# A change to a kernel

A Trainium2 kernel in raw Bass. Each change is traced through the code before it is run; then its result is given, and at the end why.

## The inputs

From the reference program:

~~~python
D_MODEL = 1024
BATCH = 1
SEQ = 512
DEPTH = 1
SB_HEADS = 16
SB_HEAD_DIM = 64
SB_WIDTH = SB_HEADS * SB_HEAD_DIM
RET_HEADS = 4
RET_QK_DIM = 256
RET_V_DIM = 2 * RET_QK_DIM
RET_QK_WIDTH = RET_HEADS * RET_QK_DIM
RET_V_WIDTH = RET_HEADS * RET_V_DIM
N_BRANCH = 2
BLOCK = 128
D_FF = -(-8 * D_MODEL // (3 * 256)) * 256
ROPE_BASE = 10000.0
EPS = 1e-6
N_MOD = 6
IN_SPLITS = (SB_WIDTH, 2 * SB_WIDTH, 3 * SB_WIDTH,
             3 * SB_WIDTH + RET_QK_WIDTH,
             3 * SB_WIDTH + 2 * RET_QK_WIDTH,
             3 * SB_WIDTH + 2 * RET_QK_WIDTH + RET_V_WIDTH,
             3 * SB_WIDTH + 2 * RET_QK_WIDTH + 2 * RET_V_WIDTH)
IN_WIDTH = 3 * SB_WIDTH + 2 * RET_QK_WIDTH + 2 * RET_V_WIDTH + N_BRANCH * D_MODEL
MEM_LEN = 256
MIX_WIDTH = D_MODEL
GDN_HEADS = 4
GDN_HEAD_DIM = 128
GDN_WIDTH = GDN_HEADS * GDN_HEAD_DIM
CFM_WIDTH = MIX_WIDTH - GDN_WIDTH
GDN_SHORT_CONV = 4
CHUNK = 64
CFM_KERNEL = 31
XATTN_HEADS = 4
D_FF_2 = 2816
FFN_CONV = 3
def setup_inputs(seed=0):
    out = dict(first_inputs(seed))
    for name, value in second_inputs(seed + 1).items():
        if name != "x":
            out[name + "_2"] = value
    return out
def setup_inputs(seed=0):
    import zlib
    import numpy as np
    out = dict(_drawn_inputs(seed))
    spreads = {}
    factors = {'g_norm1': 3.233,
     'b_branch': 8.0,
     'g_norm2': 3.221,
     'cfm_ln_b_2': 4.643,
     'ffn_conv_b_2': 3.966,
     'cfm_dw_b_2': 2.728}
    for name, (base, spread) in spreads.items():
        noise = np.random.default_rng([zlib.crc32(name.encode()), seed]).standard_normal(out[name].shape)
        drawn = base * np.exp(spread * noise) if base else spread * noise
        out[name] = jnp.asarray(drawn.astype(out[name].dtype))
    for name, factor in factors.items():
        out[name] = (out[name] * factor).astype(out[name].dtype)
    return out
~~~

## The kernel

This version passes the check below. Parts that the changes do not touch are left out, as marked.

~~~python
from contextlib import ExitStack, contextmanager
import numpy as np
import concourse.bass as bass
from concourse import mybir
F32 = mybir.dt.float32
F32R = mybir.dt.float32r
BF16 = mybir.dt.bfloat16
ALU = mybir.AluOpType
ACT = mybir.ActivationFunctionType
AX = mybir.AxisListType
P = 128
D = 1024
KT = D // P
T = 512
NB = T // P
# ... lines 16 to 21 left out
RET_H = 4
RET_QT = 2
RET_VT = 4
D_FF = 2816
FT = D_FF // P
# ... lines 27 to 60 left out
    def own(self, ins):
        ins.then_inc(self.sem, 1)
        self.at = self.at + 1
        self.eng.wait_ge(self.sem, self.at.val())
    def next(self, n=1):
        self.at = self.at + n
        self.eng.wait_ge(self.sem, self.at.val())
# ... lines 68 to 70 left out
def loop(eng, n, counts):
    start = [c.at.c for c, _ in counts]
    with eng.Fori(0, n) as i:
        for (c, per), s in zip(counts, start):
            c.at = At(s, i, per)
        yield i
        for (c, per), s in zip(counts, start):
            assert c.at.c == s + per, (str(c.sem), c.at.c - s, per)
    for (c, per), s in zip(counts, start):
        c.at = At(s + n * per)
# ... lines 81 to 129 left out
def build_program(nc, dram):
    ctx = ExitStack()
    with ctx:
# ... lines 133 to 141 left out
        def fixed(name, shape, dt=F32):
            return put(name, shape, dt)[0]
        raw = [fixed(f"raw{s}", (P, UNIT)) for s in range(RING)]
        w_hi = [fixed(f"w_hi{s}", (P, UNIT), F32R) for s in range(RING)]
        w_lo = [fixed(f"w_lo{s}", (P, UNIT), F32R) for s in range(RING)]
        resid = fixed("resid", (P, KT, T))
        x_at = at[0]
        x_hi = fixed("x_hi", (P, KT, T), F32R)
        x_lo = fixed("x_lo", (P, KT, T), F32R)
        cols = fixed("cols", (P, N_COLS))
        small = fixed("small", (P, N_SMALL))
        mod = fixed("mod", (P, N_MOD * KT))
        gain1 = fixed("gain1", (P, KT))
        gain2 = fixed("gain2", (P, KT))
        c_act = fixed("c_act", (P, KT))
        eps = fixed("eps", (P, 2))
        two_sums = fixed("two_sums", (P, KT + 1))
        nega = fixed("nega", (P, 1))
        negtri_r = fixed("negtri_r", (P, P), F32R)
        negone_r = fixed("negone_r", (P, P), F32R)
        ident_b = fixed("ident_b", (P, P), BF16)
# ... lines 163 to 169 stand in the diff
        sqacc = fixed("sqacc", (P, T))
        sqt = fixed("sqt", (P, T))
        tn = fixed("tn", (P, 2, T))
# ... lines 173 to 186 left out
        (osb_hi, osb_lo, v_sb, gates, *pairbufs), _ = overlay(
            over, ("osb_hi", (P, PAIRS, T), F32R), ("osb_lo", (P, PAIRS, T), F32R),
            ("v_sb", (P, NB, D), F32), ("gates", (P, PAIRS, T), F32),
# ... lines 190 to 237 left out
        ht2 = sqt
# ... lines 239 to 241 left out
        aux = ctx.enter_context(nc.psum_tensor("aux", [P, 6 * T], F32))
        rs = aux[:, 5 * T:6 * T]
# ... lines 244 to 254 left out
        S = {n: sem(n) for n in (
            "dve_step", "act_step", "pool_step",
# ... lines 257 to 263 stand in the diff
            "gate_ready", "msb_ready", "qk_rot", "rv_ready", "rsc_done", "rsc_ready", "oraw_ready",
# ... lines 265 to 281 left out
        def _(sp_):
            def load(u):
                s = u.slot(RING)
                if u.i is not None or u.c >= RING:
                    sp_.wait_ge(lo_ready, (u + (1 - RING)).val())
                if u.i is None:
                    src = dram["weights"][u.c]
                else:
                    src = dram["weights"][bass.ds(u.val(), 1), :, :].rearrange("a p n -> (a p) n")
                sp_.dma_start(raw[s][:], src).then_inc(raw_loaded[s], 16)
# ... lines 292 to 294 left out
            for n in range(16):
                if n >= 4:
                    sp_.wait_ge(S["ada_used"], n - 3)
# ... lines 298 to 310 left out
            with sp_.Fori(0, RET_H) as i:
                for j in range(16):
                    if 6 <= j < 14:
                        n = At(2 * KT + j - 6, i, 8)
                        sp_.wait_ge(S["ada_used"], n.val())
                        sp_.dma_start(ada1[:], dram["ada"][bass.ds(n.val(), 1), :, :]
                                      .rearrange("a p n -> (a p) n")).then_inc(S["ada1_loaded"], 16)
# ... lines 318 to 332 left out
        def _(pool):
            step = Count(pool, S["pool_step"])
            rsq, used = Count(pool, S["rsq_ready"]), Count(pool, S["rsq_used"])
            def add_square(k):
# ... lines 337 to 339 left out
                if k == KT - 1:
                    pool.sem_inc(S["sq_ready"], 1)
# ... lines 342 to 389 left out
        def _(act):
            step = Count(act, S["act_step"])
            own = {n: Count(act, S[n]) for n in S}
            def f(out, in_, func=ACT.Copy, **kw):
                return nc.scalar.activation(out, in_, func, **kw)
            def split_hi(u):
                if u.i is None and u.c >= NU:
# ... lines 397 to 399 left out
                if u.i is None and U0["gdn_in"] + 25 <= u.c < U0["gdn_in"] + 28:
                    act.wait_ge(unit_used, (u + (1 - RING)).val())
                    nc.scalar.sem_inc(hi_ready, 1)
                    return
# ... lines 404 to 412 stand in the diff
            def norm_hi(shift):
                for k in range(KT):
                    own["normed"].next()
                    own["norm_hi"].own(f(x_hi[:, k, :], tn[:, k % 2, :], ACT.Identity,
                                         bias=mod[:, shift * KT + k:shift * KT + k + 1]))
            def square_tile(k):
                if k >= 3:
                    own["rsq_used"].next()
                own["rsq_ready"].own(f(tn[:, k % 2, :] if k else sqacc[:], resid[:, k, :], ACT.Square))
            def last_square(src, u):
                act.wait_ge(unit_used, u)
                own["last_sq"].own(f(sqt[:], src, ACT.Square))
            def scaled_tile(k, gain):
                own["res_ready"].next()
                own["norm_hi"].own(f(x_hi[:, k, :], resid[:, k, :], scale=gain[:, k:k + 1]))
                if k >= 3:
                    own["rsq_used"].next()
                own["rsq_ready"].own(f(aux[:, (2 + k % 2) * T:(3 + k % 2) * T] if k else sqacc[:], resid[:, k, :], ACT.Square))
                if k == KT - 1:
                    own["rsq_used"].next(2)
# ... lines 433 to 435 left out
            for k in range(KT):
# ... lines 437 to 442 stand in the diff
            norm_hi(0)
# ... lines 444 to 450 left out
            nc.scalar.preload_act_table_set("natural_log_exp_and_others")
            u, t = At(U0["sb_qk"]), At(0)
            def qk_tile(u, t, dst, scale):
                split_hi(u + AHEAD)
                act.wait_ge(unit_used, (u + 1).val())
                own["qk_hi_ready"].own(f(dst[:], bank(t), scale=scale))
            qk_tile(u, At(0), qt_hi, SC)
            qk_tile(u + 1, At(1), kt_hi, 1.0)
            def pair(p):
                u, t = At(U0["sb_qk"] + 2 + 3 * p), At(2 if p == 0 else 1 + 4 * p)
                def exp(h):
                    own["z_ready"].next()
                    step.own(f(sp[h][:], aux[:, 3 * T * h:3 * T * h + TRI], ACT.Abs))
                    step.own(f(sp[h][:], sp[h][:], ACT.Exp, scale=-1.0))
# ... lines 465 to 491 left out
                step.own(f(gates[:, p, :], bank(t), ACT.Identity, bias=cols[:, C0["b_branch"] + p:C0["b_branch"] + p + 1]))
# ... lines 493 to 495 left out
            for n in range(PAIRS):
                own["gate_ready"].own(f(gates[:, n, :], gates[:, n, :], ACT.Sigmoid))
                if n == 0:
                    own["tile_done"].next()
# ... lines 500 to 506 stand in the diff
                    split_hi(u0 + j + AHEAD)
                act.wait_ge(unit_used, (u0 + 8).val())
                for b in range(NB):
                    own["rv_ready"].own(f(rv[:, b, :], aux[:, (2 + b) * T:(3 + b) * T]))
                def gate(e):
                    split_hi(u0 + 8 + e + AHEAD)
                    act.wait_ge(unit_used, (u0 + 8 + e + 1).val())
                    own["gate_ready"].own(f(gate_t[:, e % 2, :], bank(At(e)), ACT.Silu))
# ... lines 515 to 520 left out
                for e in range(RET_VT):
                    own["tile_done"].next()
                    own["oraw_ready"].own(f(oraw[:, e, :], bank(At(e))))
                    nc.scalar.sem_inc(acc_free[e % 2], 1)
# ... lines 525 to 531 stand in the diff
                own["tile_done"].skip(4)
                for j in range(4):
                    split_hi(u0 + 12 + j + AHEAD)
            with loop(act, 2, [(own["gate_ready"], 4), (own["merged_f"], 4), (own["merged_hi"], 4)]) as i:
                for n in range(4):
# ... lines 537 to 539 left out
                    own["gate_ready"].own(f(gate_t[:, n % 2, :], bank(At(n)), ACT.Sigmoid,
                                            bias=cols[:, bass.ds(i * 4 + (C0["b_branch"] + KT + n), 1)]))
                    nc.scalar.sem_inc(acc_free[n % 2], 1)
# ... lines 543 to 548 stand in the diff
            root(1.0 / D)
            norm_hi(3)
            with loop(act, FT // 2, [(own["gate_ready"], 2), (own["hidden_f"], 2), (own["hidden_hi"], 2)]) as i:
                for n in range(2):
# ... lines 553 to 555 left out
                    own["gate_ready"].own(f(gate_t[:, n, :], bank(t), ACT.Silu))
# ... lines 557 to 562 left out
            for j in range(24):
                split_hi(At(U0["ff_out"] + j + AHEAD))
                if j == 8:
                    own["nega_ready"].own(f(nega[0:GDN_H, 0:1], cols[0:GDN_H, C0["a_log"]:C0["a_log"] + 1], ACT.Exp))
                    nc.scalar.preload_act_table_set("natural_log_exp_and_others")
                if j in next_hi:
                    k = next_hi[j]
                    own["res_ready"].next()
                    own["norm_hi"].own(f(x_hi[:, k, :], resid[:, k, :], scale=gain1[:, k:k + 1]))
            f(sqt[:], resid[:, KT - 1, :], ACT.Square).then_inc(S["sq_ready"], 1)
# ... lines 573 to 583 left out
            def cfm_taps(m):
                for _ in range(min(m, len(taps))):
# ... lines 586 to 589 left out
                    if j == 0:
                        own["tap_ready"].own(f(cfy[:, n, :], x, ACT.Identity, scale=w,
                                               bias=cols[:, C0["cfm_b"] + n:C0["cfm_b"] + n + 1]))
# ... lines 593 to 616 left out
            def decays(c):
                own["gc_masked"].next()
                for h in range(GDN_H):
                    ins = f(dect[:, c, h * P:(h + 1) * P], aux[:, c * T + h * P:c * T + (h + 1) * P], ACT.Exp,
                            bias=ngc[:, c * 4 + h:c * 4 + h + 1])
# ... lines 622 to 730 left out
            roots(aux[:, 4 * T:4 * T + MEM], 1.0 / D, aux[:, 4 * T:4 * T + MEM], own["memroot_ready"])
# ... lines 732 to 738 left out
            root(1.0 / D)
# ... lines 740 to 747 left out
            for half in range(2):
                for j in range(4):
                    split_hi(At(U0["kv"] + 8 + 4 * half + j + AHEAD))
# ... lines 751 to 757 stand in the diff
                    own["vm_ready"].own(f(vm[:, b, half * T:(half + 1) * T], aux[:, bk * T:(bk + 1) * T]))
            XSC = (KT // XH * P) ** -0.5
            def exps(h):
                own["xmax_ready"].next()
                for t in range(NB):
                    ins = f(px[:, h % 2, t, :], aux[:, (h % 2) * 2 * T + t * MEM:(h % 2) * 2 * T + (t + 1) * MEM], ACT.Exp,
                            scale=XSC, bias=xcols[:, h % 2, 0, t:t + 1], accum_out=xcols[:, h % 2, 1, t:t + 1])
# ... lines 765 to 796 left out
            root(1.0 / D)
            for k in range(KT):
                own["res_ready"].next()
                own["norm_hi"].own(f(x_hi[:, k, :], resid[:, k, :], scale=norm_g[4][:, k:k + 1]))
# ... lines 801 to 807 stand in the diff
                own["scaled"].next()
                w = cols[:, bass.ds(n * CONV_F + (C0["ff_conv"] + CONV_F - 1), 1)]
                b = cols[:, bass.ds(n + C0["ff_conv_b"], 1)]
                own["conv0_ready"].own(f(tn[:, m, :], src, ACT.Identity, scale=w, bias=b))
# ... lines 812 to 831 left out
            with loop(act, FT // 2 - 2, [(own["scaled"], 4), (own["conv0_ready"], 4), (own["conv2_ready"], 4),
                                         (own["silu2_ready"], 2), (own["hidden_f"], 2), (own["hidden_hi"], 2)]) as i:
                for n in range(2):
                    for m in range(2):
                        split_hi(At(U0["up"] + 12 + 2 * n + m, i, 4))
# ... lines 837 to 842 stand in the diff
            root(1.0 / D)
        @block.vector
        def _(dve):
# ... lines 846 to 848 left out
            def col(name, k):
# ... lines 850 to 852 left out
            def at_tile(buf, k):
# ... lines 854 to 860 stand in the diff
            dve.wait_ge(S["consts_loaded"], 48)
            sm = {n: small[:, SM0[n]:SM0[n] + P] for n, _ in SMALL}
            ready = own["consts_ready"]
            step.own(V.memset(eps[:, 0:1], EPS))
            ready.own(V.memset(eps[:, 1:2], EPS * EPS))
            ready.own(V.tensor_copy(negtri_r[:], sm["neg_tri"]))
            ready.own(V.tensor_scalar(negone_r[:], sm["ones"], -1.0, None, ALU.mult))
            ready.own(V.tensor_copy(ident_b[:], sm["ident"]))
            ready.own(V.tensor_scalar(mask_b[:], sm["keep"], -NEG, NEG, ALU.mult, ALU.add))
            ready.own(V.tensor_scalar(causal_b[:], sm["tri"], -NEG, NEG, ALU.mult, ALU.add))
            def ada(w, dst, k):
                c = c_act[:, k:k + 1]
# ... lines 873 to 889 stand in the diff
            step.own(V.scalar_tensor_tensor(gain1[:], mod[:, KT:2 * KT], 1.0,
                                            cols[:, C0["g_norm1"]:C0["g_norm1"] + KT], ALU.add, ALU.mult))
            def norm(gain, shift):
                own["rs_ready"].next()
# ... lines 894 to 897 left out
                for k in range(KT):
                    own["normed"].own(V.scalar_tensor_tensor(tn[:, k % 2, :], resid[:, k, :], gain[:, k:k + 1], rs,
# ... lines 900 to 956 left out
            def ada_steps(n):
                for _ in range(n):
                    k = own["ada1_loaded"].at.c // 16 % KT
                    own["ada1_loaded"].next(16)
                    own["ada_used"].own(ada(ada1[:], adac, k))
            def rotate(u, dst):
                a, b = bank(At(0)), bank(At(1))
                dve.wait_ge(unit_used, (u + 1).val())
                step.own(V.tensor_tensor(dst[:, 0, :], a, cos, ALU.mult))
                step.own(V.tensor_tensor(dst[:, 1, :], a, sin, ALU.mult))
                free(At(0))
                dve.wait_ge(unit_used, (u + 2).val())
                step.own(V.tensor_tensor(sqt[:], b, sin, ALU.mult))
                step.own(V.tensor_tensor(dst[:, 0, :], dst[:, 0, :], sqt[:], ALU.subtract))
                step.own(V.tensor_tensor(sqt[:], b, cos, ALU.mult))
                free(At(1))
                own["qk_rot"].own(V.tensor_tensor(dst[:, 1, :], dst[:, 1, :], sqt[:], ALU.add))
            def square(src, first, last):
                end = own["sq_ready"] if last else step
                if first:
                    end.own(V.tensor_tensor(sqacc[:], src, src, ALU.mult))
                else:
                    step.own(V.tensor_tensor(sqt[:], src, src, ALU.mult))
                    end.own(V.tensor_tensor(sqacc[:], sqacc[:], sqt[:], ALU.add))
# ... lines 981 to 989 stand in the diff
                rotate(u0, rq)
# ... lines 991 to 995 left out
                for j in range(NB):
                    a, w = TRI_AT[j], TRI_W[j]
                    ins = V.tensor_tensor(rsc[:, a:a + w], aux[:, a:a + w], decay[:, 0:w], ALU.mult)
                    (step if j < NB - 1 else own["rsc_ready"]).own(ins)
                V.sem_inc(S["decay_free"], 1)
                own["decay_free"].skip()
                for e in range(RET_VT):
                    own["oraw_ready"].next()
                    square(oraw[:, e, :], e == 0, e == RET_VT - 1)
                for e in range(RET_VT):
                    own["gate_ready"].next()
                    own["oprod_ready"].own(V.tensor_tensor(oraw[:, e, :], oraw[:, e, :], gate_t[:, e % 2, :], ALU.mult))
# ... lines 1008 to 1015 stand in the diff
                own["tile_done"].skip(RET_VT)
                take_rs()
                for n in range(KT):
# ... lines 1019 to 1022 left out
                    evict(sqt[:], At(n))
                    step.own(V.tensor_tensor(pret[:, n, :], pret[:, n, :], sqt[:], ALU.add))
            step.own(V.scalar_tensor_tensor(gain2[:], mod[:, 4 * KT:5 * KT], 1.0,
                                            cols[:, C0["g_norm2"]:C0["g_norm2"] + KT], ALU.add, ALU.mult))
            with loop(dve, 2, [(step, 4), (own["gate_ready"], 4), (own["merged_f"], 4), (own["merged_hi"], 4),
                               (own["merged"], 4)]) as i:
                for n in range(4):
                    own["gate_ready"].next()
# ... lines 1031 to 1037 left out
            def residual(t, k, gate, last=None):
# ... lines 1039 to 1042 left out
                step.own(V.tensor_tensor(sqacc[:], sqacc[:], squares, ALU.add))
            step.own(V.memset(sqacc[:], 0.0))
            with loop(dve, 2, [(step, 12)]) as i:
                for n in range(4):
                    dve.wait_ge(unit_used, At(U0["out"] + n + 1, i, 4).val())
# ... lines 1048 to 1054 stand in the diff
                for n in range(2):
                    u, t = At(U0["ff_in"] + 2 * n + 1, i, 4), At(2 * n + 1)
                    own["gate_ready"].next()
# ... lines 1058 to 1068 left out
            for n in range(KT):
# ... lines 1070 to 1075 left out
                own["res_ready"].own(V.scalar_tensor_tensor(r, bank(At(n)), mod[:, 5 * KT + n:5 * KT + n + 1], r,
# ... lines 1077 to 1081 left out
                elif not last:
# ... lines 1083 to 1086 left out
                    else:
                        V.tensor_tensor(sqacc[:], sqacc[:], squares, ALU.add).then_inc(S["sq_ready"], 1)
# ... lines 1089 to 1096 left out
            def spread(x):
                return x.rearrange("p (h a) -> p h a", a=1).broadcast_to([P, GDN_H, P])
# ... lines 1099 to 1103 left out
            def next_residual(y, gain, x_gain):
                own["rs_ready"].next()
                own["rsq_ready"].skip(KT)
                own["rsq_used"].skip(KT - 1)
                added = aux[:, 4 * T:5 * T]
                def low(k):
# ... lines 1110 to 1112 left out
                    own["rsq_ready"].next()
                    if k:
                        own["rsq_used"].own(V.tensor_tensor(sqacc[:], sqacc[:], aux[:, (2 + k % 2) * T:(3 + k % 2) * T], ALU.add))
                for k in range(KT):
                    if y is None:
                        own["res_ready"].own(V.scalar_tensor_tensor(resid[:, k, :], resid[:, k, :], gain[:, k:k + 1], rs,
                                                                    ALU.mult, ALU.mult))
                    else:
                        step.own(V.scalar_tensor_tensor(added, y[:, k, :], gain[:, k:k + 1], rs, ALU.mult, ALU.mult))
                        own["res_ready"].own(V.tensor_tensor(resid[:, k, :], resid[:, k, :], added, ALU.add))
                    if k:
                        low(k - 1)
# ... lines 1125 to 1131 stand in the diff
                added = aux[:, 4 * T:5 * T]
# ... lines 1133 to 1136 left out
                def add_square(k):
                    own["rsq_ready"].next(2 if k == 1 else 1)
                    step.own(V.tensor_tensor(sqacc[:], sqacc[:] if k > 1 else yv_o[:, 0, :], yv_o[:, k, :], ALU.add))
                for k in range(KT):
                    step.own(V.scalar_tensor_tensor(added, yv_o[:, k, :], norm_g[3][:, k:k + 1], rs, ALU.mult, ALU.mult))
                    own["res_ready"].own(V.tensor_tensor(resid[:, k, :], resid[:, k, :], added, ALU.add))
# ... lines 1143 to 1147 left out
                for k in range(4, KT):
# ... lines 1149 to 1155 stand in the diff
            step.own(V.tensor_scalar(nega[0:GDN_H, 0:1], nega[0:GDN_H, 0:1], -1.0, None, ALU.mult))
            step.own(V.memset(gb[:], 0.0))
            step.own(V.memset(cfin[:, :, 0:CONV_C - 1], 0.0))
            own["rs_ready"].next()
            dve.wait_ge(unit_used, U0["gdn_in"] + 1)
            evict(tn[:, 1, :], t0, own["logits_ready"])
            own["rs_ready"].next()
# ... lines 1163 to 1378 left out
            def sublayer_tile(n, src, dst, home, t=None):
# ... lines 1380 to 1388 left out
                if n == 0:
                    step.own(V.tensor_copy(sqacc[:], home))
                elif n < KT - 1:
                    step.own(V.tensor_tensor(sqacc[:], sqacc[:], home, ALU.add))
                if n == KT - 2:
                    V.sem_inc(S["sq_ready"], 1)
            for n in range(KT):
# ... lines 1396 to 1408 left out
                        (step if k < KT - 1 else own["memn_ready"]).own(ins)
# ... lines 1410 to 1416 stand in the diff
                evict(qx[:, n, :], At(T0["xq"] + Q_AT[n]), own["qx_ready"])
# ... lines 1418 to 1424 left out
            def normalize(h):
                own["px_ready"].next()
                step.own(V.reciprocal(xcols[:, h % 2, 1, :], xcols[:, h % 2, 1, :]))
                own["pxn_ready"].own(V.tensor_tensor(
                    px[:, h % 2, :, :], px[:, h % 2, :, :],
                    xcols[:, h % 2, 1, :].rearrange("p (t a) -> p t a", a=1).broadcast_to([P, NB, MEM]), ALU.mult))
# ... lines 1431 to 1456 left out
            for n in range(KT):
# ... lines 1458 to 1460 left out
                    sublayer_tile(n, aux[:, n * T:(n + 1) * T], yv_o[:, n, :], squares)
# ... lines 1462 to 1468 stand in the diff
                src = up_bank(n)
                own["scaled"].own(V.tensor_tensor(src, src, rs_sb, ALU.mult))
            def up_taps(n, c):
                m, src = n % 2, up_bank(n)
                own["conv0_ready"].next()
                for d in range(1, CONV_F):
                    w, y = cols[:, bass.ds(c * CONV_F + (C0["ff_conv"] + CONV_F - 1 - d), 1)], tn[:, m, d:]
                    ins = V.scalar_tensor_tensor(y, src[:, 0:T - d], w, y, ALU.mult, ALU.add)
# ... lines 1477 to 1497 left out
            with loop(dve, FT // 2 - 3, [(step, 4), (own["scaled"], 4), (own["conv0_ready"], 4), (own["conv2_ready"], 4),
# ... lines 1499 to 1506 left out
            for n in range(KT):
                if n % 4 < 3:
                    own["tile_done"].next()
                elif n < KT - 1:
# ... lines 1511 to 1517 stand in the diff
                own["resid_ready"].own(V.tensor_tensor(resid[:, k, :], resid[:, k, :], yv2[:, k, :], ALU.add))
        @block.tensor
        def _(pe):
            own = {n: Count(pe, S[n]) for n in S}
            M = nc.tensor.matmul
            ones = small[:, SM0["ones"]:SM0["ones"] + P]
            ident = small[:, SM0["ident"]:SM0["ident"] + P]
            def wait_bank(t):
                if t.i is not None or t.c >= 2:
# ... lines 1527 to 1536 left out
            def pair_tiles(u, t, hi, lo, ready):
# ... lines 1538 to 1561 left out
            def token_tiles(u, banks, hi=x_hi, lo=x_lo, ready=None):
                for j in range(4):
                    wh, wl = weights(u + j)
                    for kk in range(2):
                        k = 2 * j + kk
                        if ready:
                            ready.next()
                        for b, bk in enumerate(banks):
                            m = three(aux[:, bk * T:(bk + 1) * T],
# ... lines 1571 to 1604 stand in the diff
                    ins = M(aux[:, at_:at_ + 1], src[:, n * P:(n + 1) * P], ones[:, 0:1], start=True, stop=True)
                ins.then_inc(S["ada_ready"], 1)
            pe.wait_ge(S["consts_loaded"], 48)
# ... lines 1608 to 1614 stand in the diff
            own["v_ready"].next(2)
            token_tiles(At(4), (4, 5, 0, 1))
# ... lines 1617 to 1685 left out
            for n in range(PAIRS):
# ... lines 1687 to 1693 stand in the diff
                    tile(u0 + n, t0 + n, x_hi, x_lo)
                token_tiles(u0 + 4, (2, 3, 4, 5))
                tile(u0 + 8, t0 + 4, x_hi, x_lo)
                own["qk_rot"].next(2)
                own["rv_ready"].next(4)
                for j in TRI_ORDER:
                    a, w = TRI_AT[j], TRI_W[j]
                    for k in range(RET_QT):
                        m = M(aux[:, a:a + w], rk[:, k, j * P:(j + 1) * P], rq[:, k, j * P:T],
                              start=k == 0 and j != 3, stop=k == RET_QT - 1, skip_group_check=True)
                m.then_inc(S["rsc_done"], 1)
                tile(u0 + 9, t0 + 5, x_hi, x_lo)
                own["rsc_ready"].next()
                for e in range(RET_VT):
# ... lines 1708 to 1715 left out
                stat()
# ... lines 1717 to 1723 stand in the diff
                    m = three(bank(t), wt(wh, at_), wt(wl, at_), orh[:, e, :], orl[:, e, :], e == 0, e == RET_VT - 1)
                    if e == RET_VT - 1:
# ... lines 1726 to 1728 left out
                for e in range(RET_VT):
# ... lines 1730 to 1732 left out
                for n in range(2, KT):
                    wait_bank(t0 + 12 + n)
                    for e in range(RET_VT):
# ... lines 1736 to 1739 left out
                        tile(At(U0[phase] + first + k, i, 4), At(t0 + first + k, i, 4), hi, lo)
# ... lines 1741 to 1747 stand in the diff
                own["hidden"].next(FT - 2)
                done = own["hidden"].at
                own["hidden"].skip(2)
                with pe.Fori(0, 2) as i:
                    for n in range(4):
                        t = At(t0 + n, i, 4)
                        wait_bank(t)
                        for k in range(FT):
                            if n == 0 and k >= FT - 2:
                                pe.wait_ge(S["hidden"], (done + (k + 3 - FT)).val())
                            at_ = n * FT + k
                            u = At(U0[phase] + at_ // KT, i, 12)
                            if at_ % KT == 0 or k == 0:
                                wh, wl = weights(u)
                            m = three(bank(t), wt(wh, at_ % KT), wt(wl, at_ % KT), hi[:, k, :], lo[:, k, :],
                                      k == 0, k == FT - 1)
                            if at_ == 4 * FT - 1:
                                weights(u + 1)
                                m.then_inc(unit_used, 2)
                            elif at_ % KT == KT - 1:
# ... lines 1768 to 1773 left out
            def two_stats():
# ... lines 1775 to 1777 left out
                M(rs, last, sqt[:], start=False, stop=True).then_inc(S["stat_ready"], 1)
                M(aux[:, 4 * T:5 * T], one, sqacc[:], start=True, stop=False)
                M(aux[:, 4 * T:5 * T], one, sqt[:], start=False, stop=True).then_inc(S["stat_ready"], 1)
# ... lines 1781 to 1803 left out
            def mask_row(c):
                own["egr_ready"].next()
                for h in range(GDN_H):
                    m = M(aux[:, c * T + h * P:c * T + (h + 1) * P], ident_b[:], causal_b[:], start=False, stop=True,
                          skip_group_check=True)
# ... lines 1809 to 1825 left out
            def beta_row(c):
                for h in range(GDN_H):
                    at_ = (c % 2) * T + h * P
                    m = M(aux[:, at_:at_ + P], gbt[:, c, 32 + h:33 + h].broadcast_to([P, P]), ident, start=True, stop=True)
                m.then_inc(S["beta_row"], 1)
            def products(c):
                own["kb_ready"].next()
                for h in range(GDN_H):
                    at_ = slice(h * T + c * P, h * T + (c + 1) * P)
# ... lines 1835 to 1950 left out
            def output_sums(c):
# ... lines 1952 to 1954 left out
                M(rs, ones, kdec[:, c * T:(c + 1) * T], start=True, stop=True).then_inc(S["ostat_done"], 1)
# ... lines 1956 to 1963 left out
            def channel_squares():
# ... lines 1965 to 1968 left out
                m.then_inc(S["stat_ready"], 1)
            within(0)
            for c in range(NB):
# ... lines 1972 to 1976 left out
                if c:
                    own["nwt_ready"].next()
                    own["s_ready"].next()
                    for h in range(GDN_H):
                        hh = slice(h * P, (h + 1) * P)
                        m = M(aux[:, T + h * P:T + (h + 1) * P], nwt[c % 2][:, hh], before[:, hh], start=False, stop=True,
                              skip_group_check=True)
# ... lines 1984 to 2009 left out
            def gated(n, first, end, last):
                out, (wh, wl) = mix_banks[n][:, first:end], mix_w[n]
                for k in range(GDN_H):
                    M(out, wt(wh, k), x_hi[:, k, first:end], start=n != 1 and first == 0 and k == 0, stop=False,
                      skip_group_check=True)
                    M(out, wt(wh, k), x_lo[:, k, first:end], start=False, stop=False, skip_group_check=True)
                    m = M(out, wt(wl, k), x_hi[:, k, first:end], start=False, stop=last and k == GDN_H - 1,
                          skip_group_check=True)
# ... lines 2018 to 2023 left out
            def memory_sums():
                own["memsq_ready"].next()
                for k in range(KT):
                    m = M(aux[:, 4 * T:4 * T + MEM], ones, msq[:, k * MEM:(k + 1) * MEM], start=k == 0, stop=k == KT - 1)
# ... lines 2028 to 2045 left out
            two_part_stat()
# ... lines 2047 to 2058 stand in the diff
            def scores(h):
                own["qx_ready"].next(2)
# ... lines 2061 to 2068 left out
            def turn_probabilities(h):
# ... lines 2070 to 2072 left out
                for mt_ in range(2):
                    for t in range(NB):
                        m = nc.tensor.transpose(aux[:, (4 + mt_) * T + t * P:(4 + mt_) * T + (t + 1) * P],
                                                px[:, h % 2, t, mt_ * P:(mt_ + 1) * P], ident)
# ... lines 2077 to 2126 left out
            project(3, 4, 8)
# ... lines 2128 to 2134 stand in the diff
                    m = three(up_bank(n), wt(wh, k), wt(wl, k), x_hi[:, k, :], x_lo[:, k, :], k == 0, k == KT - 1)
# ... lines 2136 to 2139 left out
            for k in range(KT):
                own["x_ready"].next()
                for n in range(4):
# ... lines 2143 to 2149 stand in the diff
                wh, wl = weights(u)
# ... lines 2151 to 2156 left out
            with loop(pe, FT // 2 - 2, [(own["up_free"], 2)]) as i:
                for n in range(8, 12):
# ... lines 2159 to 2161 left out
                        wait_bank(At(T0["up"] + n - 6, i, 2))
# ... lines 2163 to 2169 stand in the diff
def token_units(w):
# ... lines 2171 to 2183 left out
def gdn_units(w):
# ... lines 2185 to 2187 left out
    ab = np.concatenate([a, np.zeros((D, 28), w.dtype), b, np.zeros((D, P - 36), w.dtype)], axis=1)
# ... lines 2189 to 2257 left out
def kernel(**inputs):
# ... lines 2259 to 2262 left out
    dram = {n: nc.dram_tensor(f"in_{n}", a.shape, mybir.dt.from_np(a.dtype), kind="ExternalInput").ap()
            for n, a in arrays.items()}
    dram["out"] = nc.dram_tensor("out", (P, KT, T), F32, kind="ExternalOutput").ap()
# ... lines 2266 to 2269 left out
~~~

## The check

Each version is built for the chip and then run in the instruction-level simulator with its race detector on. The run must end, and the outputs must be finite and agree with the reference within bounds. A version can fail by a data race, a semaphore race, a deadlock, NaN or inf, wrong values, a read of memory that it has not written, or a refusal by the build. The simulator fills memory that was never written with NaN and refuses most reads of bytes that still belong to an earlier tile.

## Change 1, to the kernel above

~~~diff
--- before.py
+++ after.py
@@ -163,7 +163,6 @@
         causal_b = fixed("causal_b", (P, P), BF16)
         halves = fixed("halves", (P, LEVELS, P), BF16)
         mask_b = fixed("mask_b", (P, P), BF16)
-        rcol = fixed("rcol", (P, 32))
         spare = fixed("spare", (P, T))
         rs_sb = spare[:]
         norm_at = at[0]
@@ -257,7 +256,7 @@
             "decay_free", "decay_loaded", "consts_loaded", "x_loaded", "tables_loaded", "consts_ready", "stored",
             "ada0_loaded0", "ada0_loaded1", "ada0_loaded2", "ada0_loaded3", "ada1_loaded", "ada_used",
             "ada_ready", "c_ready_act",
-            "sq_ready", "last_sq", "stat_ready", "root_ready", "recip_ready", "rs_ready", "res_ready", "rsq_ready", "rsq_used",
+            "sq_ready", "last_sq", "stat_ready", "rs_ready", "res_ready", "rsq_ready", "rsq_used",
             "hs_ready", "hrecip_ready", "tap_ready", "tap_used", "normed", "norm_hi", "x_ready",
             "v_ready", "z_ready", "log_ready", "sp_ready", "sp_hi_ready", "sp_split",
             "log_a_ready", "prob_ready", "qk_hi_ready", "qk_ready", "vp_ready", "tile_done", "osb_hi_ready", "osb_ready",
@@ -404,9 +403,9 @@
                 if u.i is not None or u.c >= RING:
                     act.wait_ge(unit_used, (u + (1 - RING)).val())
                 f(w_hi[s][:], raw[s][:]).then_inc(hi_ready, 1)
-            def root(scale):
+            def root(scale, dst=rs):
                 own["stat_ready"].next()
-                own["root_ready"].own(f(rcol[:, 0:NB], rs[:, 0:NB], ACT.Sqrt, scale=scale, bias=eps[:, 0:1]))
+                roots(rs, scale, dst, own["rs_ready"])
             def roots(sums, scale, dst, done, small=0):
                 step.own(f(sums, sums, ACT.Ln, scale=scale, bias=eps[:, small:small + 1]))
                 done.own(f(dst, sums, ACT.Exp, scale=-0.5))
@@ -437,6 +436,7 @@
                 square_tile(k)
             own["rsq_used"].next(2)
             own["consts_ready"].next(6)
+            nc.scalar.preload_act_table_set("natural_log_exp_and_others")
             root(1.0 / D)
             for u in range(AHEAD):
                 split_hi(At(u))
@@ -500,7 +500,7 @@
                     own["osb_hi_ready"].own(f(osb_hi[:, PAIRS - 1, :], bank(At(31))))
                 split_hi(At(U0["sb_out"] + n + AHEAD))
             with loop(act, RET_H, [(own["rv_ready"], 4), (own["tile_done"], 8), (own["oraw_ready"], 4),
-                                   (own["stat_ready"], 1), (own["root_ready"], 1), (own["gate_ready"], 4),
+                                   (own["stat_ready"], 1), (own["rs_ready"], 1), (own["gate_ready"], 4),
                                    (own["oprod_ready"], 4), (own["orh_ready"], 4)]) as i:
                 u0 = At(U0["ret"], i, 16)
                 for j in range(8):
@@ -525,7 +525,8 @@
                 product_hi(0)
                 product_hi(1)
                 gate(2)
-                root(1.0 / (RET_VT * P))
+                nc.scalar.preload_act_table_set("natural_log_exp_and_others")
+                root(1.0 / (RET_VT * P), rs_sb)
                 product_hi(2)
                 gate(3)
                 product_hi(3)
@@ -543,6 +544,7 @@
                     own["merged_f"].next()
                     own["merged_hi"].own(f(m_hi[:, bass.ds(i * 4 + n, 1), :].rearrange("p a n -> p (a n)"),
                                            mt[:, n % 2, :]))
+            nc.scalar.preload_act_table_set("natural_log_exp_and_others")
             with act.Fori(0, 2) as i:
                 for n in range(4):
                     split_hi(At(U0["out"] + n + AHEAD, i, 4))
@@ -751,7 +753,7 @@
                     if half == 0 and j == 0:
                         scaled_tile(KT - 1, norm_g[2])
                 if half:
-                    root(1.0 / D)
+                    root(1.0 / D, rs_sb)
                 act.wait_ge(unit_used, U0["kv"] + 12 + 4 * half)
                 for b in range(2):
                     bk = 2 * half + b
@@ -801,7 +803,7 @@
                 own["rsq_ready"].own(f(yv_o[:, k, :], resid[:, k, :], ACT.Square))
             split_hi(At(U0["up"] + 4))
             split_hi(At(U0["up"] + 5))
-            root(1.0 / D)
+            root(1.0 / D, rs_sb)
             split_hi(At(U0["up"] + 6))
             split_hi(At(U0["up"] + 7))
             def first_tap(m, src, n):
@@ -837,6 +839,7 @@
                         first_tap(m, up_bank(8 + 2 * n + m), i * 4 + (8 + 2 * n + m))
                     gate_half()
                     hidden_half(i * 2 + (4 + n))
+            nc.scalar.preload_act_table_set("natural_log_exp_and_others")
             for u in range(U0["down"] + 1, U0["down"] + 24):
                 split_hi(At(u + AHEAD))
             last_square(bank(At(T0["down"] + 7)), U0["down"] + 24)
@@ -854,7 +857,6 @@
                 return buf[:, bass.ds(k, 1), :].rearrange("p a n -> p (a n)")
             def take_rs():
                 own["rs_ready"].next()
-                step.own(V.tensor_copy(rs_sb, rs))
             def evict(dst, t, end=None):
                 (end or step).own(V.tensor_tensor(dst, bank(t), rs_sb, ALU.mult))
                 free(t)
@@ -873,17 +875,12 @@
                 if k == 0:
                     return V.tensor_scalar(dst[:], w, c, None, ALU.mult)
                 return V.scalar_tensor_tensor(dst[:], w, c, dst[:], ALU.mult, ALU.add)
-            def invert():
-                own["root_ready"].next()
-                own["recip_ready"].own(V.reciprocal(rcol[:, 0:NB], rcol[:, 0:NB]))
             own["c_ready_act"].next()
             for m in range(2):
                 for k in range(KT):
                     n = m * KT + k
                     dve.wait_ge(S[f"ada0_loaded{n % 4}"], 16 * (n // 4 + 1))
                     own["ada_used"].own(ada(ada0[:, n % 4, :], adac0[:, m, :], k))
-                    if n == 2 * KT - 3:
-                        invert()
             own["ada_ready"].next(2)
             step.own(V.tensor_tensor(mod[:, 0:2 * KT], aux[:, 4 * T:4 * T + 2 * KT],
                                      cols[:, C0["b_ada"]:C0["b_ada"] + 2 * KT], ALU.add))
@@ -981,9 +978,9 @@
             dve.wait_ge(S["tables_loaded"], 16)
             own["tile_done"].skip(PAIRS)
             own["sq_ready"].skip(1)
-            with loop(dve, RET_H, [(own["recip_ready"], 1), (own["rs_ready"], 1), (step, 10 + 3 + 6 + 1 + 1 + 16), (own["qk_rot"], 2), (own["ada_used"], 8), (own["ada1_loaded"], 16 * KT),
+            with loop(dve, RET_H, [(own["rs_ready"], 1), (step, 10 + 3 + 6 + 1 + 16), (own["qk_rot"], 2), (own["ada_used"], 8), (own["ada1_loaded"], 16 * KT),
                                    (own["rsc_done"], 1), (own["rsc_ready"], 1), (own["decay_free"], 1),
-                                   (own["oraw_ready"], 4), (own["sq_ready"], 1), (own["root_ready"], 1),
+                                   (own["oraw_ready"], 4), (own["sq_ready"], 1),
                                    (own["gate_ready"], 4), (own["oprod_ready"], 4), (own["orh_ready"], 4),
                                    (own["or_ready"], 4), (own["ada_ready"], 1), (own["tile_done"], 8)]) as i:
                 u0 = At(U0["ret"], i, 16)
@@ -1008,8 +1005,6 @@
                     own["orh_ready"].next()
                     own["or_ready"].own(V.tensor_tensor(orl[:, e, :], oraw[:, e, :], orh[:, e, :].bitcast(F32),
                                                         ALU.subtract))
-                    if e == 2:
-                        invert()
                 own["ada_ready"].next()
                 step.own(V.tensor_tensor(mod[:, bass.ds(i * KT + 2 * KT, KT)], aux[:, 4 * T:4 * T + KT],
                                          cols[:, bass.ds(i * KT + (C0["b_ada"] + 2 * KT), KT)], ALU.add))
@@ -1048,7 +1043,6 @@
                     residual(At(n), i * 4 + n, 2)
             V.sem_inc(S["sq_ready"], 1)
             own["sq_ready"].skip()
-            invert()
             norm(gain2, mod[:, 3 * KT:4 * KT])
             with loop(dve, FT // 2, [(own["gate_ready"], 2), (own["hidden_f"], 2), (own["hidden_hi"], 2),
                                      (own["hidden"], 2)]) as i:
@@ -1125,7 +1119,6 @@
                 low(KT - 1)
                 V.sem_inc(S["sq_ready"], 1)
                 own["sq_ready"].skip()
-                invert()
                 take_rs()
             def up_residual():
                 own["rs_ready"].next()
@@ -1149,7 +1142,6 @@
                     add_square(k)
                 V.sem_inc(S["sq_ready"], 1)
                 own["sq_ready"].skip()
-                invert()
                 take_rs()
             g0, t0 = At(U0["gdn_in"]), At(T0["gdn_in"])
             own["nega_ready"].next()
@@ -1410,7 +1402,6 @@
                 elif n == 5:
                     own["mem_hi_ready"].next()
                     own["mem_ready"].own(V.tensor_tensor(mem_lo[:], memf[:], mem_hi[:].bitcast(F32), ALU.subtract))
-            invert()
             next_residual(yv, norm_g[1], norm_g[2])
             def queries(n):
                 dve.wait_ge(unit_used, U0["xq"] + n + 1)
@@ -1462,7 +1453,6 @@
                 else:
                     t = At(T0["xo"] + n - 4)
                     sublayer_tile(n, bank(t), yv_o[:, n, :], squares, t)
-            invert()
             up_residual()
             def up_scaled(n, u):
                 dve.wait_ge(unit_used, (u + 1).val())
@@ -1511,7 +1501,6 @@
                     dve.wait_ge(unit_used, U0["down"] + 12 * (n // 4 + 1))
                 t = At(T0["down"] + n)
                 sublayer_tile(n, bank(t), yv2[:, n, :], squares, t)
-            invert()
             own["rs_ready"].next()
             for k in range(KT):
                 step.own(V.scalar_tensor_tensor(yv2[:, k, :], yv2[:, k, :], norm_g[5][:, k:k + 1], rs, ALU.mult, ALU.mult))
@@ -1571,34 +1560,14 @@
                                       hi[:, k, b * P:(b + 1) * P], lo[:, k, b * P:(b + 1) * P],
                                       wh[:, kk * T:(kk + 1) * T], wl[:, kk * T:(kk + 1) * T], k == 0, k == KT - 1)
                     m.then_inc(unit_used, 1)
-            def column_sums(at_, sources, blocks=NB):
-                for k, src in enumerate(sources):
-                    for b in range(blocks):
-                        m = M(aux[:, at_ + b:at_ + b + 1], src[:, b * P:(b + 1) * P], ones[:, 0:1],
-                              start=k == 0 and b == 0, stop=k == len(sources) - 1, skip_group_check=True)
-                return m
-            def spread(at_, col, blocks=NB):
-                for b in range(blocks):
-                    m = M(aux[:, at_ + b * P:at_ + (b + 1) * P], rcol[:, col + b:col + b + 1].broadcast_to([P, P]), ident,
-                          start=True, stop=True)
-                return m
-            def stat(sources=None):
-                if sources is None:
-                    own["sq_ready"].next()
-                column_sums(5 * T, sources or [sqacc]).then_inc(S["stat_ready"], 1)
-            def spread_rs():
-                own["recip_ready"].next()
-                spread(5 * T, 0).then_inc(S["rs_ready"], 1)
+            def stat():
+                own["sq_ready"].next()
+                M(rs, ones, sqacc[:], start=True, stop=True).then_inc(S["stat_ready"], 1)
             def two_part_stat():
-                for k, (src, ready) in enumerate(((sqacc, own["sq_ready"]), (sqt, own["last_sq"]))):
-                    ready.next()
-                    for b in range(NB):
-                        m = M(aux[:, 5 * T + b:5 * T + b + 1], src[:, b * P:(b + 1) * P], ones[:, 0:1],
-                              start=k == 0 and b == 0, stop=k == 1, skip_group_check=True)
-                m.then_inc(S["stat_ready"], 1)
-            def stat_spread():
-                stat()
-                spread_rs()
+                own["sq_ready"].next()
+                M(rs, ones, sqacc[:], start=True, stop=False)
+                own["last_sq"].next()
+                M(rs, ones, sqt[:], start=False, stop=True).then_inc(S["stat_ready"], 1)
             def modulation(src, m=0):
                 for n in range(KT):
                     at_ = 4 * T + m * KT + n
@@ -1608,7 +1577,6 @@
             own["ada_used"].next(KT)
             modulation(adac0[:, 0, :])
             stat()
-            spread_rs()
             own["ada_used"].next(KT)
             modulation(adac0[:, 1, :], 1)
             token_tiles(At(0), (0, 1, 2, 3), ready=own["x_ready"])
@@ -1687,7 +1655,7 @@
                 tile(At(U0["sb_out"] + n), At(32 + n), osb_hi, osb_lo)
             t_ret = 32 + PAIRS
             pe.wait_ge(S["msb_ready"], KT)
-            with loop(pe, RET_H, [(own["qk_rot"], 2), (own["rv_ready"], 4), (own["rsc_ready"], 1), (own["sq_ready"], 1), (own["recip_ready"], 1),
+            with loop(pe, RET_H, [(own["qk_rot"], 2), (own["rv_ready"], 4), (own["rsc_ready"], 1), (own["sq_ready"], 1),
                                   (own["ada_used"], 8), (own["or_ready"], 4)]) as i:
                 u0, t0 = At(U0["ret"], i, 16), At(t_ret, i, 20)
                 for n in range(4):
@@ -1717,7 +1685,6 @@
                 tile(u0 + 11, t0 + 11, x_hi, x_lo)
                 own["ada_used"].next(KT)
                 modulation(adac)
-                spread_rs()
                 def project(n, e):
                     wh, wl = weights(u0 + 12 + n // 2)
                     at_, t = (n % 2) * RET_VT + e, t0 + 12 + n
@@ -1741,7 +1708,7 @@
             tiles("merge", KT, t_ret + 80, x_hi, x_lo)
             lead("out", t_ret + 88, m_hi, m_lo, own["merged"])
             tiles("out", KT, t_ret + 88, m_hi, m_lo, first=4)
-            stat_spread()
+            stat()
             lead("ff_in", t_ret + 96, x_hi, x_lo, own["x_ready"])
             tiles("ff_in", 2 * FT, t_ret + 96, x_hi, x_lo, first=4)
             def down(phase, t0, hi, lo):
@@ -2047,12 +2014,9 @@
             own["mem_ready"].next()
             for n in range(KT):
                 tile(At(U0["kv"] + n), At(T0["kv"] + n), mem_hi, mem_lo, width=MEM)
-                if n == 0:
-                    spread_rs()
             token_tiles(At(U0["kv"] + 8), (0, 1), mem_hi, mem_lo)
             stat()
             token_tiles(At(U0["kv"] + 12), (2, 3), mem_hi, mem_lo)
-            spread_rs()
             own["x_ready"].next(KT)
             def queries(n):
                 tile(At(U0["xq"] + n), At(T0["xq"] + Q_AT[n]), x_hi, x_lo)
@@ -2128,7 +2092,6 @@
             for n in range(4, KT):
                 tile(At(U0["xo"] + n), At(T0["xo"] + n - 4), xo_hi, xo_lo)
             two_part_stat()
-            spread_rs()
             def up_part(n, first, end):
                 wh, wl = weights(At(U0["up"] + n))
                 for k in range(first, end):
@@ -2143,7 +2106,6 @@
                     up_part(n, k, k + 1)
             stat()
             up_part(4, 0, KT // 2)
-            spread_rs()
             up_part(4, KT // 2, KT)
             up_part(5, 0, KT)
             def up_tile(n, u):
@@ -2163,7 +2125,6 @@
                     up_tile(n, At(U0["up"] + n, i, 4))
             down("down", T0["down"], g_hi, g_lo)
             two_part_stat()
-            spread_rs()
 def feature_units(w):
     k, n = w.shape
     return w.reshape(k // P, P, n // P, P).transpose(2, 1, 0, 3).reshape(n // P, P, k)
~~~

### Trace

1. Hunks in order.
 - `rcol` (P×32 F32, SBUF) goes.
 - Semaphores `root_ready` and `recip_ready` go.
 - `root` becomes a wait on `stat_ready` plus `roots(rs, scale, dst, own["rs_ready"])`, touching PSUM bank 5 and `act_step`.
 - The first norm, ret loop, out, and end of up gain table preloads.
 - The ACT ret loop list swaps `root_ready` for `rs_ready`; the ret root now targets `rs_sb`.
 - The kv and up roots target `rs_sb`.
 - `take_rs` loses its copy; `invert` and its calls go.
 - The DVE ret loop list drops one `step`, `recip_ready` and `root_ready`.
 - PE: column sums and spreads go; `stat` is one ones-matmul of 512 columns, and `two_part_stat` is two.
 - The PE ret list drops `recip_ready`; all `spread_rs` calls go.

2. Is the new matmul legal? `M(rs, ones, sqacc[:], start=True, stop=True)`: F32 operands, 128 partitions, 512 F32 columns = 2048 bytes, one bank. `two_part_stat` has start=True then start=False over the same bank, so the second adds. The result is the column sum on every partition, which is what the spread produced before. This closes.

3. Is the value right? Ln(scale·sum+eps) followed by Exp(-0.5·) is (scale·sum+eps)^-0.5, the same as Sqrt and then reciprocal. The preloaded set holds both exp and ln by the Trainium skill's ScalarE page. This closes.

4. First norm: PE `stat` waits on `sq_ready` and increments `stat_ready` to 1. ACT waits 1, runs Ln in place on `rs`, then Exp in place, and `rs_ready` reaches 1. DVE `norm` waits `rs_ready` 1. `modulation(..., 1)` writes bank 4 only, and `token_tiles(At(0), (0, 1, 2, 3))` writes banks 0 to 3, so bank 5 has no second user meanwhile. Outside a loop, `step.own` raises `act_step` and waits for precisely the new total. This closes.

5. DVE ret loop counts. `take_rs` had one `step.own`, now gone; the list goes from 10+3+6+1+1+16 = 37 to 10+3+6+1+16 = 36, a drop of one. `invert` counted only `root_ready` and `recip_ready`, both dropped from the list. The `rs_ready` entry stays at 1 for `take_rs`. The list agrees.

6. Overwriting `rs_sb` in the ret loop: can ACT's Exp of trip 1 hit it while DVE evicts of trip 0 still read it? ACT waits on `stat_ready`, which follows PE's `sq_ready` wait, which follows DVE's squares of trip 1, issued after `evict(sqt[:], At(n))` of trip 0 with a completion wait each. That order closes it. Before its trip 1 `stat`, PE also writes bank 5 through `token_tiles(u0 + 4, (2, 3, 4, 5))`. Trip 0's Exp has finished by then, since projections from n=2 need banks freed by evicts that follow `rs_ready`.

7. ACT ret loop counts. The body now calls `root(1.0 / (RET_VT * P), rs_sb)`. That runs
 `step.own(f(sums, sums, ACT.Ln, ...))` and `done.own(f(dst, sums, ACT.Exp, scale=-0.5))`.
 `rs_ready` is in the list with 1. Is `step` there? The whole list is printed: `rv_ready` 4, `tile_done` 8, `oraw_ready` 4, `stat_ready` 1, `rs_ready` 1, `gate_ready` 4, `oprod_ready` 4, `orh_ready` 4. `step` is absent. Formerly the root used `own["root_ready"]`, which was listed, and no printed call in this body used `step`.

8. What does an unlisted counter do? `loop` sets `c.at = At(s, i, per)` only for listed counters, and the assertion looks at those alone, so the build does not object. `eng.Fori(0, n)` with a yielded `i` traces the body once. With `act_step` at S before the loop, the wait after Ln is `wait_ge(act_step, S+1)` with no `i` in it.
 - Trip 0: Ln raises S to S+1 and the wait holds for it. Correct.
 - Trip 1: the semaphore is already S+1, so the wait passes at once, while Ln is to raise it to S+2.
 - Trip 3: already S+3, and the wait again asks for S+1.

9. Does something else order Ln before Exp in trips 1 to 3? Ln reads and writes `rs` (512 columns of bank 5) and Exp reads `rs` immediately behind it. The only instruction between them is that spent wait. `own["stat_ready"].next()` lies before Ln. Both are on ACT, so is the queue order enough? The Trainium skill's VectorE page says consecutive same-engine operations without a semaphore do not give a safe read-after-write, and it names a ScalarE accumulator case too; the ScalarE page says back-to-back ACTIVATEs overlap by about 93 ns. The kernel itself puts a completion wait after such producers. So Exp reads `rs` unordered with Ln's writes.

10. After the loop, `step.at` is S+1 in Python while the semaphore is S+4. Every later ACT `step.own` asks for 3 less than its own increment. The next one is the `root(1.0 / D)` after out: Ln raises to S+5 and the wait asks S+2. The same unordered pair repeats there and in later `roots` calls.

11. Other places. Is the `rs_ready` count on ACT in the GDN part consistent with 1 + 4 + 1 = 6 earlier increments? Lines 573 to 583 are left out, so nothing is decided. The kv root writes `rs_sb` after a `stat` fed by DVE's `low`, so its former readers are past. In up, the removed `spread_rs` wait stood before `up_part(4, KT // 2, KT)`; the bank of `up_bank(5)` is in left-out lines. At the end, DVE reads `rs` after `rs_ready`, which the in-place Exp raises. None of these comes before trip 1 of the ret loop.

12. Weighing. Matmul, values and DVE counts hold. The missing `(step, 1)` in the ACT ret loop leaves Ln and Exp on bank 5 without an effective wait from trip 1 onwards, on every schedule. No wait becomes too high from this, so it does not hang. A complaint about the semaphore itself is possible but ranks lower than the unordered access to `rs`. The forecast is a data race on `rs` between the two activations.

Verdict before the run: it fails with a data race (chance of passing: 5 in 100).

### Result

The version failed with a data race.

~~~text
RaceCondition: Single-core race (core 0)
READ(aux) without proper synchronization with prior op WRITE(aux) which is Activation instruction #249, but this READ is only synchronized with Activation instructions through #248.
Prior Instruction I-1704 : ACT Activation wait:S[stat_ready]>=R[Activation_tmp_1701] out=[dt.float32@aux_set+2560:[[3072, 128], [1, 512]]] in=[dt.float32@aux_set+2560:[[3072, 128], [1, 512]], dt.float32@eps_70_set:[[2, 128], [1, 1]], 0.001953125, 0] func=ActivationFunctionType.Ln  update:S[act_step]++1
Current Instruction I-1706 : ACT Activation wait:S[act_step]>=42 out=[dt.float32@spare_79_set:[[512, 128], [1, 512]]] in=[dt.float32@aux_set+2560:[[3072, 128], [1, 512]], 0, -0.5, 0] func=ActivationFunctionType.Exp  update:S[rs_ready]++1
~~~

## Trying a fix

Steps 7 to 9 found this fault: Ln is I-1704 (Activation #249), Exp is I-1706, and its fixed wait `S[act_step]>=42` covers only #248. The ACT ret loop must list `step` with 1, which also corrects the later total of step 10.

~~~diff
--- before.py
+++ after.py
@@ -501,5 +501,5 @@
                 split_hi(At(U0["sb_out"] + n + AHEAD))
             with loop(act, RET_H, [(own["rv_ready"], 4), (own["tile_done"], 8), (own["oraw_ready"], 4),
-                                   (own["stat_ready"], 1), (own["rs_ready"], 1), (own["gate_ready"], 4),
+                                   (step, 1), (own["stat_ready"], 1), (own["rs_ready"], 1), (own["gate_ready"], 4),
                                    (own["oprod_ready"], 4), (own["orh_ready"], 4)]) as i:
                 u0 = At(U0["ret"], i, 16)
~~~

With `(step, 1)` listed, the wait after Ln grows by one per trip, and the count after the loop matches the semaphore. The build asserts one step per trip; a left-out `step.own` in the body would be refused, though the earlier list held none. The remaining risk is a second fault in later sections, such as the ACT count of `rs_ready` in left-out lines 573 to 583. A pass is likely. Chance of passing: 88 in 100.

The patched version passed the check.

The run confirms that the listed counter closes the reported race and that no second fault shows in the simulator; the patched version was not run on a chip. The patch cures the fault: each trip's Exp now waits for that trip's Ln. It adds no order beyond the one the kernel already asked for and gives up nothing of the change. No other printed call of `root` stands inside a hardware loop. One sentence before the patch is wrong: the wait `S[act_step]>=42` does not reach #248. It counts only as far as the Ln of trip 0, and later activations stand between that Ln and #249; #248 is how far the message finds the read ordered in all.

## Why change 1 failed

The deciding rule is in the code of `loop`: only a listed counter gets a per-trip value, and the closing assertion looks at listed counters alone. Before the change the loop's root was one Sqrt into `rcol`, counted on the listed `root_ready`, so no Ln and Exp pair needed `act_step`.

The Trainium skill's VectorE page reports stale same-engine reads without a semaphore, a ScalarE accumulator case included. This 512-column pair was not run on a chip, so harm there is unsettled.

The trace in hindsight. Steps 7 to 9 decided it, and they hold. Step 2 is false in "which is what the spread produced before": `spread` broadcast `rcol`, the reciprocal root, and `column_sums` gave one sum per token, each on that token's partition, so neither produced column sums on every partition. Step 11 left the GDN count and the bank of `up_bank(5)` open because of left-out lines; the patched version shows no fault there in the simulator. The later stale waits of step 10 follow from the code but were not reported by the failing run, and the patched version does not have them.

To carry over. When a helper called inside a hardware loop gains an increment and wait on another counter, check that this counter is in the loop's list with the right per-trip count, especially where the loop's own assertion checks only listed counters.
